# A change to a kernel

A Trainium2 kernel in raw Bass. Each change is traced through the code before it is run; then its result is given, and at the end why.

## The inputs

From the reference program:

~~~python
D_MODEL = 1024
BATCH = 1
SEQ = 256
DEPTH = 2
N_MEM = 256
ATT_GROUPS = ((128, 1), (512, 4), (2048, 16))
N_ATT_GROUPS = len(ATT_GROUPS)
ATT_HEADS = 4
ATT_HEAD_DIM = 128
ATT_WIDTH = ATT_HEADS * ATT_HEAD_DIM
Q_BLOCK = 128
HGRN_EXPAND = 128
HGRN_WIDTH = D_MODEL
HGRN_HEADS = HGRN_WIDTH // HGRN_EXPAND
HGRN_CHUNK = 64
D_FF = 2816
X_HEADS = 4
X_HEAD_DIM = D_MODEL // X_HEADS
ROPE_THETA = 10000.0
EPS = 1e-6
IN_SIZES = (N_ATT_GROUPS * ATT_WIDTH,) * 3 + (HGRN_WIDTH,) * 4 + (D_MODEL,) * 2
N_IN = sum(IN_SIZES)
HEAD_DIM = 64
D_MIX = D_MODEL
N_HEADS_A = 4
N_HEADS_B = 4
N_HEADS_C = D_MIX // HEAD_DIM - N_HEADS_A - N_HEADS_B
ROPE_DIM = HEAD_DIM // 4
ROPE_THETA_2 = 500000.0
MOBA_BLOCK = 256
MOBA_TOPK = 3
DSA_TOPK = 256
IDX_HEADS = 8
IDX_DIM = 64
N_MOD = 9
RMS_EPS = 1e-6
NEG = -1e30
D_IN = sum(SPLIT_SIZES)
_drawn_inputs = setup_inputs
def setup_inputs(seed=0):
    out = dict(first_inputs(seed))
    for name, value in second_inputs(seed + 1).items():
        if name != "x":
            out[name + "_2"] = value
    return out
def setup_inputs(seed=0):
    import zlib
    import numpy as np
    out = dict(_drawn_inputs(seed))
    spreads = {}
    factors = {'ffn1_norm': 3.086,
     'hgrn_head_norm': 4.608,
     'xattn_norm': 8.0,
     'mem_norm': 7.478,
     'ffn2_norm': 3.87,
     'qk_g_2': 8.0,
     'out_g_2': 4.01}
    for name, (base, spread) in spreads.items():
        noise = np.random.default_rng([zlib.crc32(name.encode()), seed]).standard_normal(out[name].shape)
        drawn = base * np.exp(spread * noise) if base else spread * noise
        out[name] = __import__('jax').numpy.asarray(drawn.astype(out[name].dtype))
    for name, factor in factors.items():
        out[name] = (out[name] * factor).astype(out[name].dtype)
    return out
~~~

## The kernel

This version passes the check below. Parts that the changes do not touch are left out, as marked.

~~~python
from contextlib import ExitStack
import numpy as np
import concourse.bass as bass
from concourse import mybir
F32 = mybir.dt.float32
F32R = mybir.dt.float32r
BF16 = mybir.dt.bfloat16
I32 = mybir.dt.int32
U8 = mybir.dt.uint8
ACT = mybir.ActivationFunctionType
ALU = mybir.AluOpType
AX = mybir.AxisListType
P = 128
T = 256
# ... lines 15 to 21 left out
NG = len(GROUPS)
HEADS = 4
# ... lines 24 to 29 left out
HIGHS = 3
# ... lines 31 to 34 left out
MIX = FFN_A + FFN_TILES
M_F, M_Q, M_I = MIX, MIX + 4, MIX + 8
M_QK, M_V = MIX + 12, MIX + 24
M_OG, M_GA, M_GB = MIX + 30, MIX + 34, MIX + 38
M_YB, M_YA = MIX + 42, MIX + 46
# ... lines 40 to 96 left out
def program(nc, x_t, mem_t, pos, stream, ada, vec, con, lmask, out):
    with ExitStack() as ctx:
# ... lines 99 to 111 left out
        val = sb("val", [P, 2, NG * HEADS * DH])
# ... lines 113 to 123 left out
        prob_t = sb("prob_t", [P, NG, 3 * P])
        def at(name, shape, offset, dt=F32):
# ... lines 126 to 133 left out
        o_hi = at("o_hi", [P, KD, T], hq_at, F32R)
        o_lo = at("o_lo", [P, KD, T], hi_at, F32R)
        att_hi = at("att_hi", [P, HEADS, T], hb_at, F32R)
        att_lo = at("att_lo", [P, HEADS, T], hb_at + HEADS * T * 4, F32R)
# ... lines 138 to 161 left out
        ps = ctx.enter_context(nc.psum_tensor("ps", [P, 8, 512], F32))
        def C(at, n):
            return con_sb[:, at:at + n]
        ident, ones = C(C_ID, P), C(C_ONE, P)
# ... lines 166 to 169 left out
        for name in (
            "dve_chain", "act_chain", "pool_chain", "w_hi_ready", "w_lo_ready", "merged_hi", "mem_hi_ready", "att_hi_ready", "o_hi_ready", "silu_done", "hidden_step", "prod_done", "x_ready", "sq_ready",
            "ss_ready", "var_ready", "rstd_ready", "h_ready", "evac_done", "forget_exp", "forget_ready", "log_ready",
            "cumsum_ready", "decay_arg", "decay_exp", "e_ready", "level_done", "level_used", "a_zeroed", "rot_done",
            "rot_scaled", "rope_done", "o_done", "o_sq", "o_copied", "o_ss", "o_var", "o_rstd", "o_ready", "scores_done",
            "scores_read", "max_ready", "exp_ready", "probs_ready", "pt_done", "pt_ready", "pv_done",
            "att_ready", "yb_used", "ya_used", "merged", "mem_ready", "store", "load", "vec_ready",
# ... lines 177 to 183 left out
        S = type("S", (), s)
# ... lines 185 to 191 left out
        def high(act, l, block, p):
# ... lines 193 to 197 left out
            nc.scalar.activation(w_hi[:, p % HIGHS, :], ring[:, p % RING, :], ACT.Copy).then_inc(S.w_hi_ready, 1)
        def low(dve, block, p):
            if p >= (TILES_1, TILES_2)[block - 1]:
                return
            dve.wait_ge(S.w_hi_ready, p + 1)
            nc.vector.tensor_tensor(ring_lo[:, p % RING, :], ring[:, p % RING, :],
                                    w_hi[:, p % HIGHS, :].bitcast(F32), ALU.subtract).then_inc(S.w_lo_ready, 1)
# ... lines 205 to 211 left out
        def both(pair, k, a=0, b=T):
            return pair[0][:, k, a:b], pair[1][:, k, a:b]
        def project(pe, p, bank, src, second=None):
            pe.wait_ge(S.w_lo_ready, p + 1)
            for n in range(2):
                for k in range(KD):
                    if second and n == 0 and k == KD // 2:
                        pe.wait_ge(*second)
                    mm = triple(ps[:, bank, n * T:(n + 1) * T], weights(p, k * T + n * P, k * T + (n + 1) * P),
                                both(src, k), k == 0, k == KD - 1)
            mm.then_inc(S.tile_done, 1)
# ... lines 223 to 374 left out
        def ffn_dve(dve, l, layers, block, p0, f):
# ... lines 376 to 386 left out
            low(dve, block, p0 + HIGHS)
            gated(0, 1)
            low(dve, block, p0 + HIGHS + 1)
            ada_product(dve, l, layers, PER_FFN * f, 0)
            for i in range(1, CHUNKS):
                t = 3 * i - 1
                low(dve, block, p0 + t + HIGHS)
                gated(i, t + 1)
                low(dve, block, p0 + t + HIGHS + 1)
                low(dve, block, p0 + t + HIGHS + 2)
                ada_product(dve, l, layers, PER_FFN * f, i)
            low(dve, block, p0 + FFN_TILES - 1 + HIGHS)
        def residual(dve, p_last, bank, scale, then=None):
# ... lines 400 to 437 left out
            def _(act):
                chain = Chain(act, S.act_chain)
                act.wait_ge(S.vec_ready, 1)
                act.wait_ge(S.decay_arg, 1)
                nc.scalar.preload_act_table_set("natural_log_exp_and_others")
                nc.scalar.activation(lb[:], lb[:], ACT.Exp).then_inc(S.decay_exp, 1)
                act.wait_ge(S.mem_loaded, 16)
                norm_act(act, chain, 0, 0, e_buf[0], mem)
                act.wait_ge(S.load, 32)
                nc.scalar.activation(silu_c[:], vec_sb[:, VEC_C:VEC_C + KD], ACT.Silu)
                act.wait_ge(S.rot_scaled, 1)
                nc.scalar.activation(sin1[:], sin1[:], ACT.Sin)
                nc.scalar.activation(cos1[:], cos1[:], ACT.Sin)
            @block.vector
            def _(dve):
                chain = Chain(dve, S.dve_chain)
                dve.wait_ge(S.load, 32)
                lbv = vec_sb[:, VEC_LB:VEC_LB + DEPTH * KD].rearrange("p (l k) -> p l k", l=DEPTH)
                top = small[:, 0:KD]
                chain(nc.vector.tensor_tensor(top, lbv[:, 0, :], lbv[:, 1, :], ALU.max))
                nc.vector.tensor_tensor(lb[:], lbv, top.unsqueeze(1).broadcast_to([P, DEPTH, KD]),
                                        ALU.subtract).then_inc(S.decay_arg, 1)
                ang, turn = rope_a[:, 0, :], rope_b[:, 0, :]
                chain(nc.vector.tensor_copy(ang, pos_i[:]))
                chain(nc.vector.tensor_scalar(ang, ang, vec_sb[:, VEC_INV:VEC_INV + 1], None, ALU.mult))
                whole = 1.5 * 2.0 ** 23
                c1 = 6.28125
                c2 = float(np.float32(np.round((TWO_PI - c1) * 2.0 ** 21) / 2.0 ** 21))
                c3 = TWO_PI - c1 - c2
                for table, quarter in ((sin1, 0.0), (cos1, 0.25)):
                    chain(nc.vector.tensor_scalar(turn, ang, 1 / TWO_PI, quarter, ALU.mult, ALU.add))
                    chain(nc.vector.tensor_scalar(turn, turn, whole, None, ALU.add))
                    chain(nc.vector.tensor_scalar(turn, turn, whole, None, ALU.subtract))
                    chain(nc.vector.scalar_tensor_tensor(out=table[:], in0=turn, scalar=-c1, in1=ang,
                                                         op0=ALU.mult, op1=ALU.add))
                    for c in (c2, c3):
                        chain(nc.vector.scalar_tensor_tensor(out=table[:], in0=turn, scalar=-c, in1=table[:],
                                                             op0=ALU.mult, op1=ALU.add))
                    chain(nc.vector.tensor_scalar(table[:], table[:], quarter * TWO_PI, None, ALU.add))
                    pi = float(np.nextafter(np.float32(np.pi), np.float32(0)))
                    chain(nc.vector.tensor_scalar(table[:], table[:], pi, -pi, ALU.min, ALU.max))
                nc.vector.memset(small[:, 15:16], 0.0).then_inc(S.rot_scaled, 1)
                rstd_dve(dve, chain, 0)
                nc.vector.tensor_tensor(mem[:], mem[:], rstd[:].unsqueeze(1).broadcast_to([P, KD, T]), ALU.mult)
                dve.wait_ge(S.decay_exp, 1)
                chain(nc.vector.tensor_tensor(top, lb[:, 0, :], lb[:, 1, :], ALU.add))
                chain(nc.vector.reciprocal(top, top))
                chain(nc.vector.tensor_tensor(lb[:], lb[:], top.unsqueeze(1).broadcast_to([P, DEPTH, KD]), ALU.mult))
                chain(nc.vector.tensor_tensor(lb[:, 1, :], lb[:, 0, :], lb[:, 1, :], ALU.add))
                chain(nc.vector.tensor_tensor(lb[:, 1, :], lb[:, 1, :], lb[:, 0, :], ALU.subtract))
                chain(nc.vector.tensor_tensor(lb[:, 0, :], lb[:, 0, :], lb[:, 0, :], ALU.subtract))
                dve.wait_ge(S.lm_loaded, 16)
                nc.vector.tensor_copy(lm[:].rearrange("p a b -> p (a b)"),
                                      e_buf[1][:].rearrange("p k t -> p (k t)")[:, 0:LEVELS * P])
        nc.all_engine_barrier(sems_to_clear=layer_sems)
        levels = [P >> i for i in range(LEVELS)]
        b_flat = hb[:].rearrange("p k t -> p (k t)")
        hq_flat = hq[:].rearrange("p k t -> p (k t)")
        hi_flat = hi[:].rearrange("p a v -> p (a v)")
# ... lines 497 to 502 stand in the diff
            ffn_pe(pe, FFN_A, 0, 0)
            pe.wait_ge(S.x_ready, 4)
            norm_pe(pe, 1, e_buf[0])
            pe.wait_ge(S.ada_done, PER_FFN)
            ada_pe(pe)
            pe.wait_ge(S.h_ready, 4)
            for n in range(12):
                if n >= 3:
                    pe.wait_ge(S.evac_done, n - 2)
                (project_tok if n >= 8 else project)(pe, MIX + n, n % 3, h2)
            def rotate(n):
                pe.wait_ge(S.evac_done, 12 + n + 1)
                if n == 0:
                    pe.wait_ge(S.mod_ready, 2)
                if n >= 1:
                    pe.wait_ge(S.rot_scaled, n)
                nc.tensor.matmul(ps[:, 3, :], C(C_R1, P), qk[:, 2 * n:2 * n + 2, :].rearrange("p k t -> p (k t)"),
                                 start=True, stop=True).then_inc(S.rot_done, 1)
            def level(i):
                if i < LEVELS:
                    pe.wait_ge(S.e_ready, i + 1)
                sta, mov = (e_buf[i % 2], e_buf[i % 2]) if i < LEVELS else (hk, hq)
                for g in range(2):
                    if i >= 1:
                        pe.wait_ge(S.level_used, 2 * (i - 1) + g + 1)
                    for hd in range(4 * g, 4 * g + 4):
                        j = hd % 4
                        if i == 0:
                            mm = nc.tensor.matmul(ps[:, 4 + 2 * g, j * P:(j + 1) * P], sta[:, hd, 0:P],
                                                  mov[:, hd, P:T], start=True, stop=True)
                            continue
                        for t in range(2):
                            at = (j % 2) * T + t * P
                            mm = nc.tensor.matmul(ps[:, 4 + 2 * g + j // 2, at:at + P],
                                                  sta[:, hd, t * P:(t + 1) * P], mov[:, hd, t * P:(t + 1) * P],
                                                  start=True, stop=True)
                    mm.then_inc(S.level_done, 1)
            for i in range(LEVELS + 1):
                for n in (2 * i, 2 * i + 1):
                    pe.wait_ge(S.evac_done, 12 + n - 2)
                    (project if n < 12 else project_tok)(pe, M_QK + n, (12 + n) % 3, h2)
                    if 1 <= n <= 12:
                        rotate(n - 1)
                if i == LEVELS:
                    pe.wait_ge(S.cumsum_ready, 1)
                level(i)
            def gate_tile(n):
                pe.wait_ge(S.evac_done, 30 + n - 1 if n >= 2 else 30)
                project(pe, M_OG + n, n % 2, h2)
            gate_tile(0)
            gate_tile(1)
            for hd in range(HG):
                if hd % 4 == 0:
                    pe.wait_ge(S.level_used, 2 * LEVELS + hd // 4 + 1)
                o = ps[:, 4 + hd // 2, (hd % 2) * T:(hd % 2 + 1) * T]
                v = slice(hd * P, (hd + 1) * P)
                nc.tensor.matmul(o, hi[:, 0, v], a_hg[:, hd, 0:2, :].rearrange("p a t -> p (a t)"),
                                 start=True, stop=False, skip_group_check=True)
                mm = nc.tensor.matmul(o[:, P:T], hi[:, 1, v], a_hg[:, hd, 2, :], start=False, stop=True,
                                      skip_group_check=True)
                if hd % 4 == 3:
                    mm.then_inc(S.o_done, 1)
            gate_tile(2)
            gate_tile(3)
            for b in range(4):
                if b % 2 == 0:
                    pe.wait_ge(S.o_copied, b // 2 + 1)
                mm = nc.tensor.matmul(ps[:, 4 + b, :], ones, hq[:, 2 * b:2 * b + 2, :].rearrange("p k t -> p (k t)"),
                                      start=True, stop=True)
            mm.then_inc(S.o_ss, 1)
            gate_tile(4)
# ... lines 574 to 583 stand in the diff
                    mm = nc.tensor.matmul(ps[:, 5 + g // 2, (g % 2) * T:(g % 2 + 1) * T], q[:, P:T], k,
                                          start=True, stop=True)
                mm.then_inc(S.scores_done, 1)
            def flip(hd):
                pe.wait_ge(S.probs_ready, hd + 1)
                if hd >= 1:
                    pe.wait_ge(S.pt_ready, hd)
# ... lines 591 to 603 stand in the diff
                                     skip_group_check=True)
                    mm = nc.tensor.matmul(o[:, P:T], val[:, 1, v], prob_t[:, g, T:T + P], start=False,
                                          stop=(g == NG - 1), skip_group_check=True)
                mm.then_inc(S.pv_done, 1)
            n = 5
            for hd in range(HEADS):
                scores(hd)
                gate_tile(n)
                n += 1
                if hd >= 1:
                    weigh(hd - 1)
                if hd < 3:
                    gate_tile(n)
# ... lines 617 to 627 stand in the diff
            pe.wait_ge(S.evac_done, 42)
            for j in range(2):
                p = M_YA + j
                pe.wait_ge(S.w_lo_ready, p + 1)
                for n in range(4):
                    for k in range(HEADS):
                        mm = triple(ps[:, 2 * j + n // 2, (n % 2) * T:(n % 2 + 1) * T],
                                    weights(p, k * 512 + n * P, k * 512 + (n + 1) * P),
                                    both((att_hi, att_lo), k), k == 0, k == HEADS - 1)
                mm.then_inc(S.tile_done, 1)
            pe.wait_ge(S.mem_ready, 1)
            for n in range(2):
                pe.wait_ge(S.yb_used, n + 1)
                project(pe, M_KV0 + n, 4 + n, (mem_hi, mem_lo))
            pe.wait_ge(S.merged, 2)
            for b in range(4):
                project(pe, M_OUT + b, b, h2)
            for n in range(2, 8):
                if n < 4:
                    pe.wait_ge(S.yb_used, n + 1)
                else:
                    pe.wait_ge(S.evac_done, 42 + n - 3)
                if n == 4:
                    pe.wait_ge(S.x_ready, 8)
                    norm_pe(pe, 2, e_buf[0])
                (project if n < 4 else project_tok)(pe, M_KV1 + n - 2, 4 + n % 4, (mem_hi, mem_lo))
            pe.wait_ge(S.h_ready, 6)
            pe.wait_ge(S.rstd_ready, 3)
            for b in range(4):
                project(pe, X_Q + b, b, h2)
            def x_scores(hd):
                pe.wait_ge(S.evac_done, 50 + hd + 1)
                if hd < 2:
                    pe.wait_ge(S.evac_done, 50)
                else:
                    pe.wait_ge(S.scores_read, 2 * HEADS + hd - 1)
                for t in range(2):
                    for k in range(2):
                        mm = nc.tensor.matmul(ps[:, 4 + hd % 2, t * T:(t + 1) * T],
                                              qk[:, 8 + 2 * hd + k, t * P:(t + 1) * P], qk[:, 2 * hd + k, :],
                                              start=(k == 0), stop=(k == 1))
                mm.then_inc(S.scores_done, 1)
            def x_flip(hd):
                pe.wait_ge(S.probs_ready, HEADS + hd + 1)
                if hd >= 2:
                    pe.wait_ge(S.pt_ready, HEADS + hd - 1)
                for kt in range(2):
                    for t in range(2):
                        mm = nc.tensor.transpose(ps[:, 6 + hd % 2, kt * T + t * P:kt * T + (t + 1) * P],
                                                 prob[hd % 2][:, t * T + kt * P:t * T + (kt + 1) * P], ident)
                mm.then_inc(S.pt_done, 1)
            def x_weigh(hd):
                pe.wait_ge(S.pt_ready, HEADS + hd + 1)
                pt = prob_t[:].rearrange("p a b -> p (a b)")
                for dt in range(2):
                    for kt in range(2):
                        c = hd * XHD + dt * P
                        mm = nc.tensor.matmul(ps[:, hd, dt * T:(dt + 1) * T], val[:, kt, c:c + P],
                                              pt[:, (hd % 2) * 512 + kt * T:(hd % 2) * 512 + (kt + 1) * T],
# ... lines 687 to 690 left out
            for hd in range(HEADS):
                x_flip(hd)
                if hd + 2 < HEADS:
                    x_scores(hd + 2)
                x_weigh(hd)
            pe.wait_ge(S.att_ready, 2 * HEADS)
            for b in range(4):
                project(pe, X_O + b, 4 + b, h2)
# ... lines 699 to 701 left out
        def one_act(act, l):
# ... lines 703 to 709 left out
            norm_act(act, chain, 1, 4, e_buf[0])
            def evac(p, out, bank, func=ACT.Copy, scale=1.0):
                act.wait_ge(S.tile_done, p + 1)
                src = ps[:, bank, :]
                if len(out.shape) == 3:
                    src = src.rearrange("p (a t) -> p a t", a=2)
                nc.scalar.activation(out, src, func, scale=scale).then_inc(S.evac_done, 1)
                high(act, l, 1, p + HIGHS)
            for n in range(4):
                evac(M_F + n, hk[:, 2 * n:2 * n + 2, :], n % 3, ACT.Exp, -1.0)
            for n in range(4):
                evac(M_Q + n, hq[:, 2 * n:2 * n + 2, :], (4 + n) % 3, ACT.Copy, P ** -0.5)
            evac(M_I, hi[:, :, 0:T], 8 % 3)
            nc.scalar.preload_act_table_set("natural_log_exp_and_others")
            act.wait_ge(S.forget_ready, 1)
            nc.scalar.activation(hb[:], hb[:], ACT.Ln).then_inc(S.log_ready, 1)
            for n in range(1, 4):
                evac(M_I + n, hi[:, :, n * T:(n + 1) * T], (8 + n) % 3)
            def decay(i):
                act.wait_ge(S.decay_arg, i + 1)
                nc.scalar.activation(e_buf[i % 2][:], e_buf[i % 2][:], ACT.Exp).then_inc(S.decay_exp, 1)
            for i in range(LEVELS + 1):
                if i < LEVELS:
                    decay(i)
                for n in (2 * i, 2 * i + 1):
                    dst = qk[:, 2 * n:2 * n + 2, :] if n < 12 else val[:, :, (n - 12) * T:(n - 11) * T]
                    evac(M_QK + n, dst, (12 + n) % 3)
            def gate(n):
                if n < 4:
                    if n == 0:
                        act.wait_ge(S.e_ready, LEVELS)
                    evac(M_OG + n, hb[:, 2 * n:2 * n + 2, :], n % 2, ACT.Silu)
                else:
                    buf = e_buf[0] if n >= 8 else e_buf[1]
                    if n == 4:
                        act.wait_ge(S.level_done, 2 * LEVELS)
                    evac(M_OG + n, buf[:, 2 * (n % 4):2 * (n % 4) + 2, :], n % 2, ACT.Tanh, 0.5)
            gate(0)
            gate(1)
            for g in range(2):
                act.wait_ge(S.o_done, g + 1)
                act.wait_ge(S.level_done, 2 * LEVELS + 2)
                part = ps[:, 4 + 2 * g:6 + 2 * g, :].rearrange("p b (a t) -> p (b a) t", a=2)
                nc.scalar.activation(hk[:, 4 * g:4 * g + 4, :], part, ACT.Copy)
                nc.scalar.activation(hq[:, 4 * g:4 * g + 4, :], part, ACT.Square).then_inc(S.o_copied, 1)
            gate(2)
            gate(3)
            nc.scalar.preload_act_table_set("natural_log_exp_and_others")
            act.wait_ge(S.o_var, 1)
            chain(nc.scalar.activation(hi_flat, hq_flat, ACT.Ln))
            nc.scalar.activation(hi_flat, hi_flat, ACT.Exp, scale=-0.5).then_inc(S.o_rstd, 1)
            gate(4)
            def exps(hd):
                act.wait_ge(S.max_ready, hd + 1)
                p = prob[hd % 2]
                nc.scalar.activation(p[:, 0:3 * P], p[:, 0:3 * P], ACT.Exp, bias=small[:, 0:1],
                                     accum_out=small[:, 2:3])
                nc.scalar.activation(p[:, 3 * P:], p[:, 3 * P:], ACT.Exp, bias=small[:, 1:2],
                                     accum_out=small[:, 3:4]).then_inc(S.exp_ready, 1)
            def flipped(hd):
# ... lines 770 to 780 stand in the diff
                gate(n)
                n += 1
                if hd >= 1:
                    weighed(hd - 1)
                if hd < 3:
                    gate(n)
                    n += 1
                flipped(hd)
            weighed(HEADS - 1)
            act.wait_ge(S.vec_ready, 1)
            for k in range(KD):
                ins = nc.scalar.activation(mem_hi[:, k, :], mem[:, k, :], ACT.Copy,
                                           scale=v_now[:, V1_MEM + k:V1_MEM + k + 1])
            ins.then_inc(S.mem_hi_ready, 1)
            for b in range(4):
                act.wait_ge(S.tile_done, M_YB + b + 1)
                high(act, l, 1, M_YB + b + HIGHS)
            for j in range(2):
                act.wait_ge(S.tile_done, M_YA + j + 1)
                high(act, l, 1, M_YA + j + HIGHS)
            for j in range(2):
                act.wait_ge(S.ya_used, 2 + j + 1)
                nc.scalar.activation(h_hi[:, 4 * j:4 * j + 4, :], e_buf[1][:, 4 * j:4 * j + 4, :],
                                     ACT.Copy).then_inc(S.merged_hi, 1)
            def kv_evac(n):
                p = M_KV0 + n if n < 2 else M_KV1 + n - 2
                dst = qk[:, 2 * n:2 * n + 2, :] if n < 4 else val[:, :, (n - 4) * T:(n - 3) * T]
                evac(p, dst, 4 + n % 4)
            kv_evac(0)
            kv_evac(1)
            for b in range(4):
                act.wait_ge(S.tile_done, M_OUT + b + 1)
                high(act, l, 1, M_OUT + b + HIGHS)
            def kv_early():
                for n in range(2, 4):
                    kv_evac(n)
            norm_act(act, chain, 2, 8, e_buf[0], between=kv_early)
            for n in range(4, 8):
                kv_evac(n)
            for n in range(4):
                evac(X_Q + n, qk[:, 8 + 2 * n:10 + 2 * n, :], n)
            def x_exps(hd):
                act.wait_ge(S.max_ready, HEADS + hd + 1)
                p = prob[hd % 2]
                for t in range(2):
                    ins = nc.scalar.activation(p[:, t * T:(t + 1) * T], p[:, t * T:(t + 1) * T], ACT.Exp,
                                               bias=small[:, 4 * (hd % 2) + t:4 * (hd % 2) + t + 1],
                                               accum_out=small[:, 4 * (hd % 2) + 2 + t:4 * (hd % 2) + 3 + t])
                ins.then_inc(S.exp_ready, 1)
            def x_flipped(hd):
                act.wait_ge(S.pt_done, HEADS + hd + 1)
                if hd >= 2:
                    act.wait_ge(S.pv_done, HEADS + hd - 1)
                pt = prob_t[:].rearrange("p a b -> p (a b)")
                nc.scalar.activation(pt[:, (hd % 2) * 512:(hd % 2 + 1) * 512], ps[:, 6 + hd % 2, :],
                                     ACT.Copy).then_inc(S.pt_ready, 1)
            def x_weighed(hd):
                act.wait_ge(S.pv_done, HEADS + hd + 1)
                nc.scalar.activation(h_hi[:, 2 * hd:2 * hd + 2, :],
                                     ps[:, hd, :].rearrange("p (a t) -> p a t", a=2),
                                     ACT.Copy).then_inc(S.att_hi_ready, 1)
            x_exps(0)
            for hd in range(HEADS):
                if hd + 1 < HEADS:
# ... lines 845 to 852 left out
        def one_dve(dve, l):
# ... lines 854 to 859 left out
            norm_dve(dve, chain, 0, 0, v_now[:, V1_FFN1:V1_FFN1 + KD],
                     between=lambda: low(dve, 1, FFN_A))
            for j in range(1, HIGHS):
                low(dve, 1, FFN_A + j)
# ... lines 864 to 868 left out
            for n in range(4):
                low(dve, 1, M_F + n + HIGHS)
            dve.wait_ge(S.evac_done, 4)
            chain(nc.vector.tensor_scalar(hk[:], hk[:], 1.0, None, ALU.add))
            for hd in range(HG):
                ins = nc.vector.reciprocal(hk[:, hd, :], hk[:, hd, :])
                if hd == 2:
                    low(dve, 1, M_Q + HIGHS)
                if hd == 5:
                    low(dve, 1, M_Q + 1 + HIGHS)
            chain(ins)
            low(dve, 1, M_Q + 2 + HIGHS)
# ... lines 881 to 885 left out
            low(dve, 1, M_Q + 3 + HIGHS)
# ... lines 887 to 890 left out
            low(dve, 1, M_I + HIGHS)
# ... lines 892 to 925 left out
                nc.vector.tensor_tensor(hi_, hi_, halves(hq, half)[1], ALU.mult).then_inc(S.e_ready, 1)
            def gather(i):
                if i == 0:
                    dve.wait_ge(S.a_zeroed, 1)
                for g in range(2):
                    dve.wait_ge(S.level_done, 2 * i + g + 1)
                    if i == 0:
                        ins = nc.vector.tensor_copy(a_hg[:, 4 * g:4 * g + 4, 1, :],
                                                    ps[:, 4 + 2 * g, :].rearrange("p (a t) -> p a t", a=4))
                    else:
                        src = ps[:, 4 + 2 * g:6 + 2 * g, :].rearrange("p b (a two t) -> p (b a) two t", a=2, two=2)
                        for t in range(2):
                            ins = nc.vector.copy_predicated(
                                a_hg[:, 4 * g:4 * g + 4, 2 * t, :],
                                lm[:, i - 1, :].unsqueeze(1).broadcast_to([P, 4, P]), src[:, :, t, :])
                    ins.then_inc(S.level_used, 1)
            def rot_scale(n):
                dve.wait_ge(S.rot_done, n + 1)
                if n >= 1:
                    dve.wait_ge(S.rope_done, n)
                nc.vector.tensor_tensor(rope_b[:], ps[:, 3, :].rearrange("p (a t) -> p a t", a=2),
                                        sin1[:].unsqueeze(1).broadcast_to([P, 2, T]),
                                        ALU.mult).then_inc(S.rot_scaled, 1)
            args(0)
            for n in range(1, 4):
                low(dve, 1, M_I + n + HIGHS)
            for i in range(LEVELS + 1):
                if i >= 1:
                    gather(i - 1)
                if 0 <= 2 * i - 2 < 12:
                    rot_scale(2 * i - 2)
                if i < LEVELS:
                    factors(i)
                if i + 1 < LEVELS:
                    args(i + 1)
                low(dve, 1, M_QK + 2 * i + HIGHS)
                if 0 <= 2 * i - 1 < 12:
                    rot_scale(2 * i - 1)
                low(dve, 1, M_QK + 2 * i + 1 + HIGHS)
            gather(LEVELS)
            for n in range(4):
                low(dve, 1, M_OG + n + HIGHS)
            hk_flat = hk[:].rearrange("p k t -> p (k t)")
            dve.wait_ge(S.o_ss, 1)
            nc.vector.tensor_scalar(hq_flat, ps[:, 4:8, :].rearrange("p b t -> p (b t)"), 1.0 / P, EPS,
                                    ALU.mult, ALU.add).then_inc(S.o_var, 1)
            low(dve, 1, M_OG + 4 + HIGHS)
            def o_gated():
                dve.wait_ge(S.evac_done, 34)
                for hd in range(HG):
                    ins = nc.vector.scalar_tensor_tensor(out=hk[:, hd, :], in0=hk[:, hd, :],
                                                         scalar=v_now[:, V1_HEAD + hd:V1_HEAD + hd + 1],
                                                         in1=hb[:, hd, :], op0=ALU.mult, op1=ALU.mult)
                chain(ins)
            def o_scaled():
                dve.wait_ge(S.o_rstd, 1)
                refine(chain, hi_flat, hq_flat)
                chain(nc.vector.tensor_tensor(hk_flat, hk_flat, hi_flat, ALU.mult))
            def o_split():
                chain(nc.vector.tensor_copy(o_hi[:], hk[:]))
# ... lines 986 to 992 stand in the diff
                dve.wait_ge(S.scores_done, count + 1)
                for src, lo, hi_ in parts:
                    if mask is None:
                        ins = nc.vector.tensor_scalar(p[:, lo:hi_], src, scale, None, ALU.mult)
                    else:
                        ins = nc.vector.scalar_tensor_tensor(out=p[:, lo:hi_], in0=src, scalar=scale,
                                                             in1=mask[:, lo:hi_], op0=ALU.mult, op1=ALU.add)
                    if mask is not None:
                        ins.then_inc(S.scores_read, 1)
                if mask is None:
                    ins.then_inc(S.scores_read, 1)
                    dve.wait_ge(S.scores_read, 2 * HEADS + hd + 1)
                    cuts = ((0, T), (T, 2 * T))
                else:
                    dve.wait_ge(S.scores_read, 2 * (hd + 1))
                    cuts = ((0, 3 * P), (3 * P, 9 * P))
                for t, (lo, hi_) in enumerate(cuts):
                    ins = nc.vector.tensor_reduce(small[:, at + t:at + t + 1], p[:, lo:hi_], AX.X, ALU.max,
                                                  negate=True)
                ins.then_inc(S.max_ready, 1)
            def normalise(hd, count, at, cuts):
                p = prob[hd % 2]
                dve.wait_ge(S.exp_ready, count + 1)
                chain(nc.vector.reciprocal(small[:, at + 2:at + 4], small[:, at + 2:at + 4]))
                for t, (lo, hi_) in enumerate(cuts):
                    ins = nc.vector.tensor_scalar(p[:, lo:hi_], p[:, lo:hi_], small[:, at + 2 + t:at + 3 + t],
                                                  None, ALU.mult)
                ins.then_inc(S.probs_ready, 1)
            for hd in range(HEADS):
                parts = ((ps[:, 4, 0:3 * P], 0, 3 * P),
                         (ps[:, 5:7, :].rearrange("p b t -> p (b t)")[:, 0:6 * P], 3 * P, 9 * P))
                if hd >= 2:
                    dve.wait_ge(S.pt_done, hd - 1)
                soften(hd, parts, hd, C(C_M1, 9 * P), DH ** -0.5, 0)
                if hd < 3:
                    (o_gated, o_scaled, o_split)[hd]()
                normalise(hd, hd, 0, ((0, 3 * P), (3 * P, 9 * P)))
                low(dve, 1, M_OG + 5 + 2 * hd + HIGHS)
                if hd >= 1:
                    att_low(hd - 1)
                if hd < 3:
                    low(dve, 1, M_OG + 6 + 2 * hd + HIGHS)
            att_low(HEADS - 1)
            dve.wait_ge(S.mem_hi_ready, 1)
            for k in range(KD):
                ins = nc.vector.scalar_tensor_tensor(out=mem_lo[:, k, :], in0=mem[:, k, :],
                                                     scalar=v_now[:, V1_MEM + k:V1_MEM + k + 1],
                                                     in1=mem_hi[:, k, :].bitcast(F32), op0=ALU.mult, op1=ALU.subtract)
            ins.then_inc(S.mem_ready, 1)
            dve.wait_ge(S.evac_done, 42)
            for b in range(4):
                dve.wait_ge(S.tile_done, M_YB + b + 1)
                part = e_buf[0][:, 2 * b:2 * b + 2, :].rearrange("p k t -> p (k t)")
                nc.vector.scalar_tensor_tensor(out=part, in0=part, scalar=1.0, in1=ps[:, 4 + b, :],
                                               op0=ALU.add, op1=ALU.mult).then_inc(S.yb_used, 1)
                low(dve, 1, M_YB + b + HIGHS)
            dve.wait_ge(S.yb_used, 4)
            for j in range(2):
                dve.wait_ge(S.tile_done, M_YA + j + 1)
                part = e_buf[1][:, 4 * j:4 * j + 4, :].rearrange("p k t -> p (k t)")
                nc.vector.scalar_tensor_tensor(out=part, in0=part, scalar=1.0,
                                               in1=ps[:, 2 * j:2 * j + 2, :].rearrange("p b t -> p (b t)"),
                                               op0=ALU.add, op1=ALU.mult).then_inc(S.ya_used, 1)
                dve.wait_ge(S.ya_used, 2 * j + 1)
                nc.vector.tensor_tensor(part, part, e_buf[0][:, 4 * j:4 * j + 4, :].rearrange("p k t -> p (k t)"),
                                        ALU.add).then_inc(S.ya_used, 1)
                low(dve, 1, M_YA + j + HIGHS)
            for j in range(2):
                dve.wait_ge(S.merged_hi, j + 1)
                nc.vector.tensor_tensor(h_lo[:, 4 * j:4 * j + 4, :], e_buf[1][:, 4 * j:4 * j + 4, :],
                                        h_hi[:, 4 * j:4 * j + 4, :].bitcast(F32), ALU.subtract).then_inc(S.merged, 1)
            for n in range(2):
                low(dve, 1, M_KV0 + n + HIGHS)
            residual(dve, lambda b: M_OUT + b, 0, 0.5, lambda b: low(dve, 1, M_OUT + b + HIGHS))
            def kv_lows():
                low(dve, 1, M_KV1 + HIGHS)
                low(dve, 1, M_KV1 + 1 + HIGHS)
            norm_dve(dve, chain, 2, 8, v_now[:, V1_X:V1_X + KD], between=kv_lows)
            for n in range(2, 6):
                low(dve, 1, M_KV1 + n + HIGHS)
            for b in range(4):
                low(dve, 1, X_Q + b + HIGHS)
            x_cuts = ((0, T), (T, 2 * T))
            def x_soften(hd):
                if hd >= 2:
                    dve.wait_ge(S.pt_done, HEADS + hd - 1)
                soften(hd, ((ps[:, 4 + hd % 2, :], 0, 2 * T),), HEADS + hd, None, XHD ** -0.5, 4 * (hd % 2))
            def x_low(hd):
                dve.wait_ge(S.att_hi_ready, HEADS + hd + 1)
                nc.vector.tensor_tensor(h_lo[:, 2 * hd:2 * hd + 2, :], ps[:, hd, :].rearrange("p (a t) -> p a t", a=2),
                                        h_hi[:, 2 * hd:2 * hd + 2, :].bitcast(F32),
                                        ALU.subtract).then_inc(S.att_ready, 1)
            x_soften(0)
            for hd in range(HEADS):
                if hd == 0:
                    x_soften(1)
                normalise(hd, HEADS + hd, 4 * (hd % 2), x_cuts)
                if 1 <= hd < HEADS - 1:
                    x_soften(hd + 1)
                if hd >= 1:
                    x_low(hd - 1)
            x_low(HEADS - 1)
            residual(dve, lambda b: X_O + b, 4, 1.0, lambda b: low(dve, 1, X_O + b + HIGHS))
# ... lines 1096 to 1164 left out
        pt2 = prob_t
# ... lines 1166 to 1171 left out
        def two_pe(pe, l):
# ... lines 1173 to 1180 left out
            def tile(n):
# ... lines 1182 to 1193 left out
                else:
                    project(pe, p, n % 3, h2)
# ... lines 1196 to 1221 left out
            for t in range(2):
                mm = nc.tensor.transpose(ps[:, 2, T + t * P:T + (t + 1) * P], fq[:, 4, t * P:(t + 1) * P], ident)
# ... lines 1224 to 1260 left out
            def flip(n):
                pe.wait_ge(S.probs_ready, n + 1)
                if n >= 1:
                    pe.wait_ge(S.pt_ready, n)
                for c, at in enumerate((0, P, 2 * P)):
                    mm = nc.tensor.transpose(ps[:, 6, c * P:(c + 1) * P], prob_2[n % 2][:, at:at + P], ident)
# ... lines 1267 to 1287 left out
            def pair_sums(j):
                pe.wait_ge(S.o_sq, j + 1)
                if j >= 1:
                    pe.wait_ge(S.o_var, j)
# ... lines 1292 to 1296 left out
            for i in range(HEADS_2 + 3):
# ... lines 1298 to 1306 left out
                if 0 <= n < HEADS_2:
                    weigh(n, pt2[:, n % 2, :], n * HD, 0, S.pt_ready, S.pv_done)
# ... lines 1309 to 1311 left out
            pe.wait_ge(S.o_ready, HEADS_2 // 2)
            for b in range(4):
                project(pe, Z_O + b, b, h2)
# ... lines 1315 to 1317 left out
        def two_act(act, l):
# ... lines 1319 to 1326 left out
            def evac(n):
# ... lines 1328 to 1330 left out
                if n == 2:
                    nc.scalar.activation(fq[:, 4, :], ps[:, 2, 0:T], ACT.Copy).then_inc(S.evac_done, 1)
                elif n < 2:
                    nc.scalar.activation(fq[:, 2 * n:2 * n + 2, :], src, ACT.Copy).then_inc(S.evac_done, 1)
                elif n < 7:
# ... lines 1336 to 1340 left out
                    nc.scalar.activation(fq[:, at:at + 2, :], src, ACT.Copy).then_inc(S.evac_done, 1)
                elif n < 11:
                    nc.scalar.activation(val[:, :, (n - 7) * T:(n - 6) * T], src, ACT.Copy).then_inc(S.evac_done, 1)
                else:
                    at = 13 + 2 * (n - 11)
                    nc.scalar.activation(fq[:, at:at + 2, :], src, ACT.Copy).then_inc(S.evac_done, 1)
# ... lines 1347 to 1357 left out
            nc.scalar.activation(w_idx[:].rearrange("p (t n) -> p t n", t=2),
                                 ps[:, 2, T:2 * T].rearrange("p (t n) -> p t n", t=2)[:, :, HD:HD + IDX],
                                 ACT.Copy).then_inc(S.wi_ready, 1)
            act.wait_ge(S.rope_done, 3)
            nc.scalar.activation(fq[HD:P, 4, :], fq[0:HD, 4, :], ACT.Copy).then_inc(S.ki_ready, 1)
# ... lines 1363 to 1388 left out
            def flipped(n):
# ... lines 1390 to 1392 left out
                nc.scalar.activation(pt2[:, n % 2, :], ps[:, 6, 0:3 * P], ACT.Copy).then_inc(S.pt_ready, 1)
                act.wait_ge(S.arg_ready, n + 1)
                nc.scalar.activation(st[:, 6 + n % 2, :], st[:, 6 + n % 2, :], ACT.Exp).then_inc(S.a_ready, 1)
            def pair_out(j):
# ... lines 1397 to 1399 left out
                nc.scalar.activation(hk_pairs[:, j, :, :], src, ACT.Copy)
                nc.scalar.activation(e_buf[0][:, 2 * j:2 * j + 2, :], src, ACT.Square).then_inc(S.o_sq, 1)
            def pair_rstd(j):
                act.wait_ge(S.o_var, j + 1)
                r = e_buf[0][:, 2 * j:2 * j + 2, :]
                chain(nc.scalar.activation(r, e_buf[1][:, 2 * j:2 * j + 2, :], ACT.Ln))
                nc.scalar.activation(r, r, ACT.Exp, scale=-0.5).then_inc(S.o_rstd, 1)
# ... lines 1407 to 1422 left out
        def two_dve(dve, l):
# ... lines 1424 to 1438 left out
            norm_dve(dve, chain, 0, 0, parts[1], parts[0], between=lambda: low(dve, 2, FFN_C))
            for j in range(1, HIGHS):
                low(dve, 2, FFN_C + j)
# ... lines 1442 to 1473 left out
            low(dve, 2, Z_QI + HIGHS)
            for j in range(N_ROPE):
                if j < NORMED:
                    low(dve, 2, Z_QI + j + 1 + HIGHS)
                rope(j)
                if j >= NORMED:
                    low(dve, 2, Z_QI + j + 1 + HIGHS)
# ... lines 1481 to 1497 left out
            for r in range(TOPK // 8):
# ... lines 1499 to 1508 left out
                if r % 3 == 2:
                    low(dve, 2, Z_V + 1 + r // 3 + HIGHS)
# ... lines 1511 to 1513 left out
            for n in range(3, 8):
                low(dve, 2, Z_V + n + HIGHS)
# ... lines 1516 to 1552 left out
            def pair_var(j):
                dve.wait_ge(S.o_ss, j + 1)
                nc.vector.tensor_scalar(e_buf[1][:, 2 * j:2 * j + 2, :].rearrange("p k t -> p (k t)"), ps[:, 3, :],
                                        1.0 / HD, EPS, ALU.mult, ALU.add).then_inc(S.o_var, 1)
            def pair_scaled(j):
                dve.wait_ge(S.o_rstd, j + 1)
# ... lines 1559 to 1567 left out
                nc.vector.tensor_tensor(h_lo_pairs[:, j, :, :], hk_pairs[:, j, :, :],
                                        h_hi_pairs[:, j, :, :].bitcast(F32), ALU.subtract).then_inc(S.o_ready, 1)
# ... lines 1570 to 1582 left out
            residual(dve, lambda b: Z_O + b, 0, parts[5], lambda b: low(dve, 2, Z_O + b + HIGHS))
# ... lines 1584 to 1687 left out
def layer_one(a, l):
    w = a["w_in"][l]
    aw = NG * HEADS * DH
# ... lines 1691 to 1696 left out
    tiles += list(a["w_att_branch"][l].reshape(HEADS, P, 2, 512).transpose(2, 1, 0, 3).reshape(2, P, TILE))
# ... lines 1698 to 1708 left out
    part, at = {}, 0
# ... lines 1710 to 1763 left out
~~~

## The check

Each version is built for the chip and then run in the instruction-level simulator with its race detector on. The run must end, and the outputs must be finite and agree with the reference within bounds. A version can fail by a data race, a semaphore race, a deadlock, NaN or inf, wrong values, a read of memory that it has not written, or a refusal by the build. The simulator fills memory that was never written with NaN and refuses most reads of bytes that still belong to an earlier tile. The race detector takes semaphore waits and drains, with what follows from them, as order. Queue order serves between TensorE's matmuls and transposes, except in the row-tile case below; on another engine it does not order a compute instruction's write after an earlier compute instruction's read, whatever the distance. It also counts as data races, when nothing orders them, two engines on one PSUM bank and 32-partition quadrant, reads included; two matmuls from different row tiles of one tiling mode into one bank and quadrant; and two Pool instructions in which different Q7 cores both read or both write the same 16 partitions, the cores being counted from each operand's start partition. A wait on an engine's compute instruction covers its earlier compute instructions. Most reads of SBUF or PSUM bytes last written under another tensor's name are refused, padding included.

## Change 1, to the kernel above

~~~diff
--- before.py
+++ after.py
@@ -497,6 +497,8 @@
         def halves(buf, half):
             v = buf[:].rearrange("p k (g two c) -> p (k g) two c", two=2, c=half)
             return v[:, :, 0, :], v[:, :, 1, :]
+        def flipped_block(j):
+            return ps[:, 2 + j // 4, (j % 4) * P:(j % 4 + 1) * P] if j < 8 else ps[:, 7, T:T + P]
         def one_pe(pe, l):
             norm_pe(pe, 0, e_buf[0])
             ada_pe(pe)
@@ -574,10 +576,9 @@
             def scores(hd):
                 if hd == 0:
                     pe.wait_ge(S.rope_done, 12)
-                    pe.wait_ge(S.o_rstd, 1)
+                    pe.wait_ge(S.o_var, 1)
                 else:
                     pe.wait_ge(S.scores_read, 2 * hd)
-                    pe.wait_ge(S.pt_ready, hd)
                 for g in range(NG):
                     q, k = qk[:, g * HEADS + hd, :], qk[:, (NG + g) * HEADS + hd, :]
                     nc.tensor.matmul(ps[:, 4, g * P:(g + 1) * P], q[:, 0:P], k[:, 0:P], start=True, stop=True)
@@ -591,13 +592,13 @@
                 p = prob[hd % 2]
                 for g in range(NG):
                     for c, at in enumerate((g * P, 3 * P + g * T, 3 * P + g * T + P)):
-                        mm = nc.tensor.transpose(ps[:, 2 + g, c * P:(c + 1) * P], p[:, at:at + P], ident)
+                        mm = nc.tensor.transpose(flipped_block(3 * g + c), p[:, at:at + P], ident)
                 mm.then_inc(S.pt_done, 1)
             def weigh(hd):
                 pe.wait_ge(S.pt_ready, hd + 1)
                 if hd >= 1:
                     pe.wait_ge(S.att_ready, hd)
-                o = ps[:, 7, (hd % 2) * T:(hd % 2 + 1) * T]
+                o = ps[:, 7, 0:T]
                 for g in range(NG):
                     v = slice((g * HEADS + hd) * DH, (g * HEADS + hd + 1) * DH)
                     nc.tensor.matmul(o, val[:, 0, v], prob_t[:, g, 0:T], start=(g == 0), stop=False,
@@ -617,11 +618,10 @@
                     n += 1
                 flip(hd)
             pe.wait_ge(S.scores_read, 2 * HEADS)
+            pe.wait_ge(S.o_ready, 1)
+            project(pe, M_YB, 4, (o_hi, o_lo))
             weigh(HEADS - 1)
-            pe.wait_ge(S.o_ready, 1)
-            for b in (0, 1, 2):
-                if b == 0:
-                    pe.wait_ge(S.pt_ready, HEADS)
+            for b in (1, 2):
                 project(pe, M_YB + b, 4 + b, (o_hi, o_lo))
             pe.wait_ge(S.att_ready, HEADS)
             project(pe, M_YB + 3, 7, (o_hi, o_lo))
@@ -770,11 +770,12 @@
                 act.wait_ge(S.pt_done, hd + 1)
                 if hd >= 1:
                     act.wait_ge(S.pv_done, hd)
-                nc.scalar.activation(prob_t[:], ps[:, 2:5, 0:3 * P], ACT.Copy).then_inc(S.pt_ready, 1)
+                pt = prob_t[:].rearrange("p a b -> p (a b)")
+                nc.scalar.activation(pt[:, 0:8 * P], ps[:, 2:4, :].rearrange("p b t -> p (b t)"), ACT.Copy)
+                nc.scalar.activation(pt[:, 8 * P:], flipped_block(8), ACT.Copy).then_inc(S.pt_ready, 1)
             def weighed(hd):
                 act.wait_ge(S.pv_done, hd + 1)
-                nc.scalar.activation(att_hi[:, hd, :], ps[:, 7, (hd % 2) * T:(hd % 2 + 1) * T],
-                                     ACT.Copy).then_inc(S.att_hi_ready, 1)
+                nc.scalar.activation(att_hi[:, hd, :], ps[:, 7, 0:T], ACT.Copy).then_inc(S.att_hi_ready, 1)
             n = 5
             for hd in range(HEADS):
                 exps(hd)
@@ -986,7 +987,7 @@
                 nc.vector.tensor_tensor(o_lo[:], hk[:], o_hi[:].bitcast(F32), ALU.subtract).then_inc(S.o_ready, 1)
             def att_low(hd):
                 dve.wait_ge(S.att_hi_ready, hd + 1)
-                nc.vector.tensor_tensor(att_lo[:, hd, :], ps[:, 7, (hd % 2) * T:(hd % 2 + 1) * T],
+                nc.vector.tensor_tensor(att_lo[:, hd, :], ps[:, 7, 0:T],
                                         att_hi[:, hd, :].bitcast(F32), ALU.subtract).then_inc(S.att_ready, 1)
             def soften(hd, parts, count, mask, scale, at):
                 p = prob[hd % 2]
~~~

### Trace

1. The hunks, in order.
- `flipped_block(j)` is new: j 0..3 go to bank 2, 4..7 to bank 3, and j = 8 to bank 7 columns 256..383.
- `scores`: the hd = 0 wait changes from `o_rstd` to `o_var`, and the wait on `pt_ready, hd` goes.
- `flip`: transposes go to `flipped_block(3*g + c)` instead of banks 2, 3, 4.
- `weigh`: output is always bank 7 columns 0..255; the alternate half goes.
- Tail: `M_YB` (bank 4) is projected before `weigh(3)`, and the wait on `pt_ready, HEADS` goes.
- `flipped`: two ACT copies, banks 2..3 (1024 columns) and block 8 (128 columns), with the increment on the second.
- `weighed` and `att_low`: both read bank 7 columns 0..255.

2. Shapes. Is the flattened `prob_t` consistent? `prob_t[P, 3, 384]` is 1152 columns per partition. Block (g, c) belongs at 384g + 128c = 128(3g + c), so j = 3g + c lands at 128j. Blocks 0..7 fill 0..1023, which are exactly banks 2 and 3 in order, and block 8 fills 1024..1151. `weigh` reads `prob_t[:, g, 0:T]` and `T:T+P`, the same places. Operands are ACT reads of PSUM with fp32 SBUF output, which is legal. The second copy carries the increment, and a wait on it covers the first.

3. `scores(0)` with `o_var`. Banks 4..7 held the `ones` sums, read by DVE's `tensor_scalar(hq_flat, ps[:, 4:8, :]...)`, which itself increments `o_var`. The earlier ACT reads of those banks end at `o_copied`, already waited before the sums. Scores 0 (banks 4, 5, 6) and flip 0 (banks 2, 3, 7) are therefore after the last reads there that these lines show. The scores operands are in `qk`, covered by `rope_done, 12`.

4. `scores(hd)` without `pt_ready, hd`. Formerly flip wrote bank 4 and ACT read it, so scores needed that wait. Now flip uses 2, 3, 7 and scores 4, 5, 6, which are disjoint. The reads of previous scores are covered by `scores_read, 2*hd`. `prob[hd % 2]` is still protected on DVE by `pt_done, hd - 1` for hd >= 2.

5. Bank 7 now has two uses: the `weigh` result in columns 0..255, read by ACT `weighed` and DVE `att_low`, and block 8 in columns 256..383, written by PE `flip` and read by ACT `flipped`. All 128 partitions are involved, so all four quadrants are shared. The Trainium skill's PSUM page says that different engines on one bank and quadrant collide even at disjoint columns, reads against reads included. So what orders `flip(hd)` after the reads of `weigh(hd-1)`?

6. First trip, hd = 0. PE runs scores(0), gate_tile(5), gate_tile(6), flip(0); no `weigh` has run, and ACT flipped(0) reads block 8 alone. `weigh(0)` comes later behind `pt_ready, 1`, so it is after that read. This trip is clean.

7. Trip hd = 1. PE runs scores(1), gate_tile(7), weigh(0) with `pv_done` = 1, gate_tile(8), flip(1).
- ACT runs exps(1), gate(7), weighed(0) waiting `pv_done, 1`, gate(8), flipped(1).
- DVE runs soften(1), o_scaled, normalise(1), a `low`, att_low(0) waiting `att_hi_ready, 1`.
- flip(1) waits `probs_ready, 2` and `pt_ready, 1`. `probs_ready` 2 comes from normalise(1), which stands before att_low(0) on DVE and depends on `exp_ready, 2`, from exps(1), which stands before weighed(0) on ACT. `pt_ready` 1 comes from flipped(0). Neither covers weighed(0) or att_low(0).

8. Could gate_tile(8), between weigh(0) and flip(1), supply the order? It waits `evac_done, 30 + 8 - 1` = 37, which is gate(6), issued on ACT in trip 0. Its `w_lo_ready` count is M_OG + 9, and tile M_OG + 8 is made by `low(dve, 1, M_OG + 5 + 0 + HIGHS)`, also in trip 0. Neither reaches weighed(0). So flip(1)'s block 8 transpose writes bank 7 while ACT's `activation(att_hi[:, 0, :], ps[:, 7, 0:T])` or DVE's `tensor_tensor(att_lo[:, 0, :], ps[:, 7, 0:T], ...)` may be reading it.

9. The printed `flip` holds only these two waits, and the diff's context continues straight at `p = prob[hd % 2]`; no `att_ready` wait exists there. `weigh(hd)` does wait `att_ready, hd`, but it runs after flip(hd). Formerly no order was needed, since bank 7 belonged to `weigh` and its readers only.

10. Trip hd = 3. PE runs scores(3), gate_tile(11), weigh(2), then flip(3) with no gate tile in between. `probs_ready, 4` and `pt_ready, 3` again precede weighed(2) and att_low(2), so the conflict is closer still.

11. A second pair exists: ACT flipped(1) reads block 8 after `pt_done, 2`, while DVE att_low(0) reads bank 7 after `att_hi_ready, 1`. ACT issues weighed(0) first, but it waits on nothing from att_low before flipped(1). These are two engines reading one bank with no order.

12. Tail. `M_YB` into bank 4 waits `scores_read, 8` and `o_ready, 1`. `o_split` runs in DVE trip 2 and depends on no later PE work. Its `w_lo` tile M_OG + 12 is made by `low` in trip 2 (M_OG + 5 + 4 + 3), so there is no cycle. Banks 5 and 6 follow the scores reads. Bank 7 for `M_YB + 3` waits `att_ready, HEADS`, which covers weighed(3) and att_low(3). M_YA's banks 2 and 3 follow flipped(3), since weigh(3) waits `pt_ready, 4`.

13. Would values break on their own? weigh(hd) overwrites columns 0..255 only after `att_ready, hd`, and the block 8 columns are disjoint from them, so the addresses hold correct data. The fault is in the shared bank only.

14. Weighing: layout, deadlock and tail close. The bank 7 conflict does not: from hd = 1 no wait orders PE's block 8 transpose, or ACT's read of it, against the readers of the previous head's output. The detector goes by order rather than timing, so a bank conflict report is expected at flip(1).

Verdict before the run: it fails with a data race (chance of passing: 4 in 100).

### Result

The version failed with a data race.

~~~text
PsumBankConflict: PSUM bank conflict (core 0): PE WRITE(ps) and the earlier DVE READ(ps) both use PSUM bank 7, partitions 0-31, and nothing orders them: the earlier instruction is DVE instruction #416 and engine PE is only synchronized with DVE instructions through #414.
Prior Instruction I-9158 : DVE TensorTensor wait:S[att_hi_ready]>=1 out=[dt.float32r@att_lo_59_set:[[1024, 128], [1, 256]]] in=[dt.float32@ps_set+3584:[[4096, 128], [1, 256]], dt.float32@att_hi_58_set:[[1024, 128], [1, 256]]] op=AluOpType.subtract  update:S[att_ready]++1
Current Instruction I-4270 :  PE Matmult out=[dt.float32@ps_set+3840:[[4096, 128], [1, 128]]] in=[dt.float32@con_sb_set:[[2048, 128], [1, 128]], dt.float32@prob1_61_set+1024:[[1152, 128], [1, 128]]] start_tensor_calc=True stop_tensor_calc=True is_transpose=True tile_size=(128, 128) tile_position=(0, 0)  update:S[pt_done]++1
~~~

## Trying a fix

Steps 7 to 9 found it: DVE #416, `att_low(0)` raising `att_ready`, reads bank 7 at byte 3584; PE's block 8 transpose in `flip(1)` writes byte 3840, synchronized through #414 only. `flip` needs `att_ready >= hd`, which covers both readers and closes step 11's pair.

~~~diff
--- before.py
+++ after.py
@@ -590,4 +590,5 @@
                 if hd >= 1:
                     pe.wait_ge(S.pt_ready, hd)
+                    pe.wait_ge(S.att_ready, hd)
                 p = prob[hd % 2]
                 for g in range(NG):
~~~

`att_low(hd - 1)` follows `weighed(hd - 1)`, so the wait covers both readers, and `pt_done` carries that order to `flipped(hd)`. The risk is a deadlock, but `weigh(hd - 1)` stands before `flip(hd)` on PE, and the `low` before `att_low(hd - 1)` needs only gate tile 5 + 2 * hd, issued before that `weigh`. A later fault, in the tail or left-out lines, could still show, though the printed tail closes. Chance of passing: 91 in 100.

The patched version passed the check.

The pass confirms that the wait orders the bank's users for the checker and that the printed order does not deadlock; the patched version was not run on a chip. It cures the fault. The try says "byte 3584" and "byte 3840", but both count fp32 elements: 3584 is 7 × 512. Blocks 0 to 7 in banks 2 and 3 now wait too; a wait before block 8 alone would do.

## Why change 1 failed

The check and its message give the rule: two engines on one PSUM bank and quadrant need an order, even at disjoint columns. Before the change the transposes used banks 2 to 4, and bank 7's only writer in the head loop, `weigh`, waited `att_ready`.

A chip would be harmed when the two accesses overlap. The Trainium skill's PSUM page says that such pairs raise `PSUM_COLLISION` and that colliding readers mostly get wrong data.

The trace in hindsight. The trace's verdict was right, by the right cause. Steps 7 to 9 decided it, and they hold: neither wait of `flip(1)`, nor `gate_tile(8)` before it, reaches `att_low(0)`.

The message names the DVE reader. The ACT reader, `weighed(0)`, was equally unordered with `flip(1)` in the code, but the message does not name it. The second pair, of step 11, had no report of its own. The patched version does not have it, since `flipped(1)` waits `pt_done` 2, which now follows `att_ready` 1. The pass of the patched version also settles the tail of step 12 for the checker.

To carry over. When a change packs a new PSUM output into a bank whose other columns are in use, check that its write and its reads are each ordered against every access by another engine to that bank and quadrant, reads against reads included, and not just against accesses to its own columns.
